# A change to a kernel

A Trainium2 kernel in Tile. Each change is traced through the code before it is run; then its result is given, and at the end why.

## The inputs

From the reference program:

~~~python
D_MODEL = 1024
BATCH = 1
SEQ = 512
DEPTH = 1
N_META = 16
CONV_WIDTH = D_MODEL
CONV_KERNEL = 31
RWKV_HEAD = 64
RWKV_HEADS = D_MODEL // RWKV_HEAD
RWKV_WIDTH = RWKV_HEADS * RWKV_HEAD
DECAY_LORA = 64
ICLR_LORA = 64
GATE_LORA = 160
D_FF = 2816
FFN_KERNEL = 3
ALPHA = (2.0 * DEPTH) ** 0.25
BETA = (8.0 * DEPTH) ** -0.25
LN_EPS = 1e-5
GN_EPS = 64e-5
N_RWKV_COLS = 3 * RWKV_WIDTH + DECAY_LORA + ICLR_LORA + GATE_LORA
N_IN = 2 * CONV_WIDTH + N_RWKV_COLS + 2 * D_MODEL
kernel_name = "hybrid_conformer_rwkv7_gated_deepnorm"
_first_inputs = setup_inputs
_narrow_inputs = setup_inputs
~~~

The reference program's inputs, by name, type and shape:

~~~text
x: float32 [1, 512, 1024]
meta_tokens: float32 [16, 1024]
ln_in_g: float32 [1024]
ln_in_b: float32 [1024]
w_in: float32 [1, 1024, 7456]
b_gate: float32 [1, 2048]
conv_dw: float32 [1, 31, 1024]
conv_dw_b: float32 [1, 1024]
conv_ln_g: float32 [1, 1024]
conv_ln_b: float32 [1, 1024]
w_conv_out: float32 [1, 1024, 1024]
rwkv_mu: float32 [1, 3360]
w0: float32 [1, 1024]
w_decay_up: float32 [1, 64, 1024]
a0: float32 [1, 1024]
a_up: float32 [1, 64, 1024]
g_up: float32 [1, 160, 1024]
k_k: float32 [1, 1024]
k_a: float32 [1, 1024]
r_k: float32 [1, 16, 64]
lnx_g: float32 [1, 1024]
lnx_b: float32 [1, 1024]
w_rwkv_out: float32 [1, 1024, 1024]
w_o: float32 [1, 1024, 1024]
ln1_g: float32 [1, 1024]
ln1_b: float32 [1, 1024]
ffn_up: float32 [1, 1024, 5632]
ffn_dw: float32 [1, 3, 5632]
ffn_down: float32 [1, 2816, 1024]
ln2_g: float32 [1, 1024]
ln2_b: float32 [1, 1024]
~~~

## The kernel

This version passes the check below. Parts that the changes do not touch are left out, as marked.

~~~python
from contextlib import ExitStack
import numpy as np
import concourse.bass as bass
import concourse.tile as tile
from concourse import mybir
from concourse.masks import make_identity
from concourse._compat import with_exitstack
F32 = mybir.dt.float32
F32R = mybir.dt.float32r
AF = mybir.ActivationFunctionType
ALU = mybir.AluOpType
PSUM = bass.MemoryType.PSUM
DRAM = bass.MemoryType.DRAM
P = 128
D = 1024
NK = D // P
SEQ = 512
NMETA = 16
T = SEQ + NMETA
HD = 64
NH = 16
NCH = 9
OFF = 64 - NMETA
DFF = 2816
NF = DFF // P
KC = 31
Q0 = 14
NQ = T - Q0
HALF = ((0, 272), (272, 528))
QH = ((14, 272), (272, 528))
C_RW = 2048
C_R, C_K, C_V = C_RW, C_RW + 1024, C_RW + 2048
C_LORA = C_RW + 3072
C_GA = C_LORA + 288
C_GB = C_GA + 1024
ALPHA = 2.0 ** 0.25
LN_EPS = 1e-5
GN_EPS = 64e-5
EXPM05 = float(np.exp(-0.5))
BACK = 3000
GATES = (2, 2, 2)
UPW = 4
@with_exitstack
def hybrid_block(ctx: ExitStack, tc: tile.TileContext, a, out, dbg=None):
    nc = tc.nc
    V, S, G, TE = nc.vector, nc.scalar, nc.gpsimd, nc.tensor
    def dump(name, ap):
        if dbg is not None and name in dbg:
            nc.sync.dma_start(out=dbg[name], in_=ap)
    def pool(stack, name, side, **kw):
        return stack.enter_context(tc.tile_pool(name=name, bufs=1, side=side, reuse_waits="tile", **kw))
    front = tc.high_priority
    def back():
        return tc.high_priority(offset=-BACK)
    def behind(ins, first, why):
        tc.add_manual_dep(ins.ins, first.ins.name, mybir.DependencyInfo(mybir.DependencyClass.NoSync,
                                                                mybir.DependencyReason.DATA), reason=why)
    cp = pool(ctx, "const", "left")
    dr = ctx.enter_context(tc.tile_pool(name="scratch", bufs=1, space=DRAM))
    ctx_w, ctx_h, ctx_ps = ExitStack(), ExitStack(), ExitStack()
    wp = pool(ctx_w, "weights", "left")
    hp = pool(ctx_h, "hpool", "left")
    psp = pool(ctx_ps, "ps", "left", space=PSUM)
    def bank(tag, bufs):
        return psp.tile([P, 512], F32, name="ps_" + tag, tag=tag, bufs=bufs)
    gbank = lambda: bank("g", 3)
    xbank = lambda: bank("x", 2)
    abank = lambda: bank("a", 2)
    mbank = lambda: bank("m", 1)
    ident = cp.tile([P, P], F32, name="ident")
    make_identity(nc, ident)
    eps_ln = cp.tile([P, 1], F32, name="eps_ln")
    G.memset(eps_ln, LN_EPS)
    eps_gn = cp.tile([P, 1], F32, name="eps_gn")
    G.memset(eps_gn, GN_EPS)
    ones_d = cp.tile([P, P], F32, name="ones_d")
    G.memset(ones_d, 1.0 / D)
    bones = cp.tile([P, P], F32, name="bones")
# ... lines 79 to 81 left out
    e2 = cp.tile([P, 2], F32, name="e2")
# ... lines 83 to 85 left out
    cmask = cp.tile([P, P], F32, name="cmask")
    G.memset(cmask, 1.0)
    for r0 in (0, 64):
        G.affine_select(out=cmask[r0:r0 + 64, 0:64], in_=cmask[r0:r0 + 64, 0:64], pattern=[[1, 64]],
                        compare_op=ALU.is_gt, fill=0.0, base=0, channel_multiplier=-1)
        G.affine_select(out=cmask[r0:r0 + 64, 64:128], in_=cmask[r0:r0 + 64, 64:128], pattern=[[1, 64]],
                        compare_op=ALU.is_ge, fill=0.0, base=0, channel_multiplier=-1)
    smask = cp.tile([P, NCH, 65], F32, name="smask")
    G.memset(smask, 1.0)
    G.memset(smask[:, :, 0:1], 0.0)
    w0_init = cp.tile([64, 16], F32, name="w0_init")
    V.tensor_tensor(out=w0_init, in0=ident[0:64, 0:16], in1=ident[0:64, 16:32], op=ALU.add)
    V.tensor_tensor(out=w0_init, in0=w0_init, in1=ident[0:64, 32:48], op=ALU.add)
    V.tensor_tensor(out=w0_init, in0=w0_init, in1=ident[0:64, 48:64], op=ALU.add)
    prm = cp.tile([P, 128 + 27 + 31 * 8 + 3 * 44], F32, name="prm")
    names = ["ln_in_g", "ln_in_b", "w0", "a0", "k_k", "k_a", "r_k", "lnx_g", "lnx_b", "conv_dw_b",
             "conv_ln_g", "conv_ln_b", "ln1_g", "ln1_b"]
    col = {n: 8 * i for i, n in enumerate(names)}
    C_BG, C_MU, C_CW, C_FW = 112, 128, 155, 155 + 248
    hhi = hp.tile([P, NK, T], F32R, name="hhi")
    hlo = hp.tile([P, NK, T], F32R, name="hlo")
    def pcol(c, j=0, n=1):
        return prm[:, c + j:c + j + n]
    def par(name, j):
        return prm[:, col[name] + j:col[name] + j + 1]
    def split(dst_hi, dst_lo, src, hi_engine="s"):
        if hi_engine == "s":
            S.copy(out=dst_hi, in_=src)
        else:
            V.tensor_copy(out=dst_hi, in_=src)
        V.tensor_tensor(out=dst_lo, in0=src, in1=dst_hi.bitcast(F32), op=ALU.subtract)
    def wload(dram, c0, nk=NK, wpool=None, tag="w", bufs=2):
        wpool = wpool or wp
        with front():
            raw = wpool.tile([P, nk, P], F32, name=tag + "r", tag=tag + "r", bufs=2)
            nc.sync.dma_start(out=raw, in_=dram[:, c0:c0 + P].rearrange("(k p) n -> p k n", p=P))
            hi = wpool.tile([P, nk, P], F32R, name=tag + "h", tag=tag + "h", bufs=bufs)
            lo = wpool.tile([P, nk, P], F32R, name=tag + "l", tag=tag + "l", bufs=bufs)
            split(hi, lo, raw)
        return hi, lo
    def gemm(ps, w, xh, xl, sl, nk=NK):
        wh, wl = w
        for k in range(nk):
            TE.matmul(ps, wh[:, k, :], xh(k, sl), start=(k == 0), stop=False)
            TE.matmul(ps, wl[:, k, :], xh(k, sl), start=False, stop=False)
            TE.matmul(ps, wh[:, k, :], xl(k, sl), start=False, stop=(k == nk - 1))
    hh = lambda k, sl: hhi[:, k, sl]
    hl = lambda k, sl: hlo[:, k, sl]
    w_in = a["w_in"][0]
    with tc.tile_pool(name="start", bufs=1, side="right", reuse_waits="tile") as st:
        xt = []
        for i in range(5):
            n = NMETA if i == 0 else P
            x_t = st.tile([P, D], F32, name=f"x_t{i}")
            src = a["meta_tokens"] if i == 0 else a["x"][0, (i - 1) * P:i * P, :]
            nc.sync.dma_start(out=x_t[:n], in_=src)
            xt.append((x_t, n))
        rows = [st.tile([P, P], F32, name=f"prow{i}") for i in range(6)]
        for n, c in col.items():
            src = a[n].rearrange("(r p) -> r p", p=P) if len(a[n].shape) == 1 else \
                (a[n][0].rearrange("(r q) n -> r (q n)", q=2) if n == "r_k" else
                 a[n][0].rearrange("(r p) -> r p", p=P))
            G.dma_start(out=rows[0][c:c + 8, :], in_=src)
        G.dma_start(out=rows[0][112:128, :], in_=a["b_gate"][0].rearrange("(r p) -> r p", p=P))
        mu = a["rwkv_mu"][0]
        G.memset(rows[1], 0.0)
        G.dma_start(out=rows[1][0:26, :], in_=mu[0:3328].rearrange("(r p) -> r p", p=P))
        G.dma_start(out=rows[1][26:27, 0:32], in_=mu[3328:3360].rearrange("(r p) -> r p", p=32))
        cw = a["conv_dw"][0].rearrange("j (c p) -> (j c) p", p=P)
        G.dma_start(out=rows[2], in_=cw[0:128])
        G.dma_start(out=rows[3][0:120, :], in_=cw[128:248])
        fw = a["ffn_dw"][0].rearrange("j (c p) -> (j c) p", p=P)
        G.dma_start(out=rows[4][0:88, :], in_=fw[0:88])
        G.dma_start(out=rows[5][0:44, :], in_=fw[88:132])
        c0 = 0
        for r, n in zip(rows, (128, 27, 128, 120, 88, 44)):
            pt = mbank()
            TE.transpose(pt[:, 0:n], r[0:n, :], ident[0:n, 0:n])
            V.tensor_copy(out=prm[:, c0:c0 + n], in_=pt[:, 0:n])
            c0 += n
        for x_t, n in xt:
            stt = st.tile([P, 2, 6], F32, name="stt", bufs=2)
            for i in range(2):
                V.bn_stats(out=stt[:n, i, :], in_=x_t[:n, 512 * i:512 * i + 512])
            mv = st.tile([P, 2], F32, name="mv", bufs=2)
            V.bn_aggr(out=mv[:n], in_=stt[:n])
            rs = st.tile([P, 1], F32, name="rs", bufs=2)
            S.activation(out=rs[:n], in_=mv[:n, 1:2], func=AF.Sqrt, bias=eps_ln[:n])
            V.reciprocal(out=rs[:n], in_=rs[:n])
            V.tensor_scalar(out=x_t[:n], in0=x_t[:n], scalar1=mv[:n, 0:1], scalar2=rs[:n],
                            op0=ALU.subtract, op1=ALU.mult)
        for hf, (t0, t1) in enumerate(HALF):
            for c in range(NK):
                pt = gbank()
                cols = 0
                for x_t, n in (xt[0:3] if hf == 0 else xt[3:5]):
                    TE.transpose(pt[:, cols:cols + n], x_t[0:n, c * P:(c + 1) * P], ident[0:n, 0:n])
                    cols += n
                hf_t = st.tile([P, 272], F32, name="hf_t", bufs=3)
                S.activation(out=hf_t[:, :cols], in_=pt[:, :cols], func=AF.Identity,
                             scale=par("ln_in_g", c), bias=par("ln_in_b", c))
                split(hhi[:, c, t0:t1], hlo[:, c, t0:t1], hf_t[:, :cols], "v")
        dump("hhi", hhi.bitcast(F32))
        dump("hlo", hlo.bitcast(F32))
    drv = cp.tile([P, 8 * 7 + 27 + 248 + 16], F32, name="drv")
    D_NKK, D_HKK, D_HKA, D_FKA, D_HW0, D_HA0 = (8 * i for i in range(6))
    D_OMU, D_HCW, D_HBG = 56, 83, 331
    def dcol(c, j=0, n=1):
        return drv[:, c + j:c + j + n]
    def derive(dst, src, n, mul, add=0.0):
        V.tensor_scalar(out=drv[:, dst:dst + n], in0=prm[:, src:src + n], scalar1=mul, scalar2=add,
                        op0=ALU.mult, op1=ALU.add)
    derive(D_OMU, C_MU, 27, -1.0, 1.0)
    derive(D_NKK, col["k_k"], 8, -1.0)
    derive(D_HKK, col["k_k"], 8, 0.5)
    derive(D_HKA, col["k_a"], 8, 0.5)
    derive(D_FKA, col["k_a"], 8, -0.5, 1.0)
    derive(D_HW0, col["w0"], 8, 0.5)
    derive(D_HA0, col["a0"], 8, 0.5)
# ... lines 205 to 208 left out
    ra = pool(ctx_a1, "proj", "right")
    c_dr = dr.tile([NK, P, NQ], F32, name="c_dr")
    o_dr = dr.tile([NK, P, NQ], F32, name="o_dr")
    g_dr = dr.tile([2 * NK, P, NQ], F32, name="g_dr")
    ya_dr = dr.tile([NK, P, NQ], F32, name="ya_dr")
    def shifted_gemm(dst, off, w, mi, rows=P):
        G.memset(dst[:, 0:off + 1], 0.0)
        for t0, t1 in HALF:
# ... lines 217 to 226 left out
    lx = ra.tile([P, T], F32, name="lx")
    lg0 = sp.tile([P, T], F32, name="lg0")
    lg1 = sp.tile([32, T], F32, name="lg1")
    for i, (dst, rows_) in enumerate(((lx, P), (lg0, P), (lg1, 32))):
        shifted_gemm(dst, 0, wload(w_in, C_LORA + P * i), 24 + i, rows_)
    S.activation(out=lx[0:64, :], in_=lx[0:64, :], func=AF.Tanh)
    for t_ in (lg0, lg1):
        S.activation(out=t_, in_=t_, func=AF.Tanh, scale=0.5)
        V.tensor_scalar(out=t_, in0=t_, scalar1=0.5, scalar2=0.5, op0=ALU.mult, op1=ALU.add)
    def rkv(p):
        k = ra.tile([P, OFF + T], F32, name="k", bufs=2)
        v = ra.tile([P, 64 + OFF + T], F32, name="v", bufs=2)
        r = ra.tile([P, OFF + T], F32, name="r", bufs=2)
        for i, (dst, c, off) in enumerate(((k, C_K, OFF), (v, C_V, OFF + 64), (r, C_R, OFF))):
            shifted_gemm(dst, off, wload(w_in, c + P * p), p + (8, 16, 0)[i])
        return r, k, v
    def prep(p, r, k, v):
        wup = ra.tile([P, P], F32, name="wup", bufs=2)
        nc.sync.dma_start(out=wup[0:64, :], in_=a["w_decay_up"][0, :, P * p:P * p + P])
        nc.sync.dma_start(out=wup[64:128, :], in_=a["a_up"][0, :, P * p:P * p + P])
        E = ra.tile([P, NCH, 65], F32, name="E")
        cum = ra.tile([P, NCH, 65], F32, name="cum")
        Ei = ra.tile([P, NCH, 65], F32, name="Ei")
        th = ra.tile([P, OFF + T], F32, name="th")
        G.memset(E, 0.0)
        G.memset(th[:, 0:OFF], 0.0)
        for hf, (t0, t1) in enumerate(HALF):
# ... lines 254 to 268 left out
        V.tensor_scalar(out=E[:, :, 1:65], in0=E[:, :, 1:65], scalar1=-0.5 * EXPM05, scalar2=-0.5 * EXPM05,
                        op0=ALU.mult, op1=ALU.add)
        V.tensor_tensor_scan(out=cum.rearrange("p c t -> p (c t)"), data0=smask.rearrange("p c t -> p (c t)"),
                             data1=E.rearrange("p c t -> p (c t)"), initial=0.0, op0=ALU.mult, op1=ALU.add)
        S.activation(out=E, in_=cum, func=AF.Exp)
        S.activation(out=Ei, in_=cum, func=AF.Exp, scale=-1.0)
        lc = sp.tile([P, NCH], F32, name="lc", bufs=4)
        V.tensor_copy(out=lc, in_=E[:, :, 64])
        AR = sp.tile([P, NCH, P], F32, name="AR", bufs=2)
        BK = ra.tile([P, NCH, P], F32, name="BK", bufs=1)
        c3 = lambda x: x.rearrange("p (c t) -> p c t", t=64)
        r3, k3, th3 = c3(r), c3(k), c3(th)
        V.scalar_tensor_tensor(out=AR[:, :, 0:64], in0=k3, scalar=dcol(D_NKK, p), in1=E[:, :, 0:64],
                               op0=ALU.mult, op1=ALU.mult)
        V.tensor_tensor(out=AR[:, :, 64:128], in0=r3, in1=E[:, :, 1:65], op=ALU.mult)
        V.scalar_tensor_tensor(out=BK[:, :, 0:64], in0=th3, scalar=1.0, in1=k3, op0=ALU.add, op1=ALU.mult)
        V.scalar_tensor_tensor(out=BK[:, :, 0:64], in0=BK[:, :, 0:64], scalar=dcol(D_HKK, p),
                               in1=Ei[:, :, 1:65], op0=ALU.mult, op1=ALU.mult)
        sq = ra.tile([P, OFF + T], F32, name="sq", tag="tmp", bufs=2)
        S.activation(out=sq, in_=k, func=AF.Square, scale=par("k_k", p))
        S.activation(out=th, in_=th, func=AF.Identity, scale=dcol(D_HKA, p), bias=dcol(D_FKA, p))
        V.tensor_tensor(out=BK[:, :, 64:128], in0=k3, in1=th3, op=ALU.mult)
        rk = ra.tile([P, OFF + T], F32, name="rk", tag="tmp", bufs=2)
        V.scalar_tensor_tensor(out=c3(rk), in0=r3, scalar=par("r_k", p), in1=BK[:, :, 64:128],
                               op0=ALU.mult, op1=ALU.mult)
        V.tensor_tensor(out=BK[:, :, 64:128], in0=BK[:, :, 64:128], in1=Ei[:, :, 1:65], op=ALU.mult)
# ... lines 295 to 298 left out
        nsc = ra.tile([P, NCH, 2], F32, name="nsc", bufs=2)
        G.memset(nsc[64:128], 1.0)
        V.tensor_scalar(out=nsc[0:64, 0, :], in0=pm[0:64, 0:2], scalar1=1e-24, scalar2=None, op0=ALU.max)
        V.tensor_scalar(out=nsc[0:64, 1:9:2, :], in0=pm[0:64, 2:10].rearrange("p (c h) -> p c h", h=2),
                        scalar1=1e-24, scalar2=None, op0=ALU.max)
        V.tensor_scalar(out=nsc[0:64, 2:9:2, :], in0=pm[64:128, 2:10].rearrange("p (c h) -> p c h", h=2),
                        scalar1=1e-24, scalar2=None, op0=ALU.max)
        V.reciprocal(out=nsc[0:64], in_=nsc[0:64])
        bv = sp.tile([P, NQ], F32, name="bv", bufs=4)
        for t0, t1 in QH:
# ... lines 309 to 313 left out
        Gt = sp.tile([P, 2, NCH, P], F32, name="Gt", bufs=2)
# ... lines 315 to 324 left out
        BT = sp.tile([P, NCH, P], F32, name="BT", bufs=2)
        UV = sp.tile([P, NCH, P], F32, name="UV", bufs=2)
        for c0, c1 in ((0, 1), (1, 5), (5, 9)):
# ... lines 328 to 340 left out
    a21 = sp.tile([P, 8, P], F32, name="a21")
    t22 = sp.tile([P, 8, P], F32, name="t22")
    G.memset(a21, 0.0)
    G.memset(t22, 0.0)
    def solve(prs):
        dA = dr.tile([32, 64, 64], F32, name="dA", bufs=2)
        dA0 = dr.tile([4, 16, 16], F32, name="dA0", bufs=2)
        dT = dr.tile([2, 32, 32, 32], F32, name="dT", bufs=2)
        dT0 = dr.tile([64, 16], F32, name="dT0", bufs=2)
# ... lines 350 to 354 left out
        L = sp.tile([P, 32, 32], F32, name="L")
        W = sp.tile([P, 16, 32], F32, name="W")
        L0 = sp.tile([64, 16, 16], F32, name="L0")
        W0 = sp.tile([64, 16], F32, name="W0")
        a21s = sp.tile([P, 8, 32], F32, name="a21s", tag="s22")
# ... lines 360 to 375 left out
        S.copy(out=W0, in_=w0_init)
# ... lines 377 to 379 left out
        tmp = sp.tile([P, 160], F32, name="stmp")
# ... lines 381 to 393 left out
        G.dma_start(out=dT0, in_=W0)
# ... lines 395 to 398 left out
        t11 = sp.tile([P, 8, 32], F32, name="t11")
        t22s = sp.tile([P, 8, 32], F32, name="t22s", tag="s22")
# ... lines 401 to 409 left out
        t11n = sp.tile([P, 8, 32], F32, name="t11n")
        V.transpose(out=t11n.rearrange("p u t -> p (u t)"), in_=t11.rearrange("p u t -> p (u t)"))
        for i in range(4):
            S.copy(out=t22[32 * i:32 * i + 32, :, 32 * i:32 * i + 32], in_=t22s[32 * i:32 * i + 32])
        pt = abank()
        for u in range(8):
            TE.matmul(pt[:, 32 * u:32 * u + 32], a21[:, u, :], t11n[:, u, :], start=True, stop=True)
        pp = sp.tile([P, 8, 32], F32, name="pp", tag="t11")
        S.copy(out=pp, in_=pt[:, 0:256].rearrange("p (u t) -> p u t", t=32))
# ... lines 419 to 424 left out
    def chain(prs):
        Y = sp.tile([P, 5, 2 * P], F32, name="Y")
        G.memset(Y[0:64, 0, :], 0.0)
        for pr in prs:
            pr["S"] = sp.tile([P, P], F32, name="S0", bufs=2)
            G.memset(pr["S"], 0.0)
        mm = lambda o, l, r, start: TE.matmul(o, l, r, start=start, stop=True, skip_group_check=True)
        for c in range(NCH):
            for i, pr in enumerate(prs):
                X = xbank()
                Gt, UV, St = pr["G"], pr["UV"], pr["S"]
                if c > 0:
                    TE.matmul(X[:, 0:P], pr["AR"][:, c, :], St, start=True, stop=False, skip_group_check=True)
                for h in range(2):
                    hs = slice(64 * h, 64 * h + 64)
                    mm(X[0:64, hs], Gt[64:128, h, c, 0:64], UV[64:128, c, hs], c == 0 and h == 0)
                R = sp.tile([64, P], F32, name="R", bufs=3)
                S.copy(out=R, in_=X[0:64, 0:P])
                for h in range(2):
                    hs = slice(64 * h, 64 * h + 64)
                    mm(X[0:64, P + 64 * h:P + 64 * h + 64], Gt[0:64, h, c, 0:64], R[:, hs], False)
                S.copy(out=UV[0:64, c, :], in_=X[0:64, P:2 * P])
                for h in range(2):
                    hs = slice(64 * h, 64 * h + 64)
                    mm(X[64:128, hs], Gt[:, h, c, 64:128], UV[:, c, hs], c == 0 and h == 0)
                y0 = 0 if c % 2 == 1 else 64
                if c < NCH - 1:
                    mm(X[:, 2 * P:3 * P], pr["BT"][:, c, :], UV[:, c, :], False)
                    if c > 0:
                        SL = sp.tile([P, P], F32, name="SL", bufs=2)
                        S.activation(out=SL, in_=St, func=AF.Copy, scale=pr["lc"][:, c:c + 1])
                    for h in range(2):
                        hs = slice(64 * h, 64 * h + 64)
                        xs = X[hs, 2 * P + 64 * h:2 * P + 64 * h + 64]
                        if c > 0:
                            V.scalar_tensor_tensor(out=St[hs, hs], in0=xs, scalar=pr["lc"][hs, c:c + 1],
                                                   in1=SL[hs, hs], op0=ALU.mult, op1=ALU.add)
                        else:
                            V.tensor_scalar(out=St[hs, hs], in0=xs, scalar1=pr["lc"][hs, c:c + 1], scalar2=None,
                                            op0=ALU.mult)
                S.copy(out=Y[y0:y0 + 64, (c + 1) // 2, P * i:P * i + P], in_=X[64:128, 0:P])
        return Y
    def finish(prs, Y):
        yv = Y.rearrange("p s (h n) -> p (s h) n", n=HD)
        ng = 5 * 4
        mean = sp.tile([P, ng], F32, name="gmean")
        V.tensor_reduce(out=mean, in_=yv, axis=mybir.AxisListType.X, op=ALU.add)
        V.tensor_scalar(out=mean, in0=mean, scalar1=1.0 / HD, scalar2=None, op0=ALU.mult)
        V.tensor_tensor(out=yv, in0=yv, in1=mean.unsqueeze(2).broadcast_to([P, ng, HD]), op=ALU.subtract)
        ysq = sp.tile([P, ng, HD], F32, name="ysq")
        S.activation(out=ysq, in_=yv, func=AF.Square)
        var = sp.tile([P, ng], F32, name="gvar")
        V.tensor_reduce(out=var, in_=ysq, axis=mybir.AxisListType.X, op=ALU.add)
        S.activation(out=var, in_=var, func=AF.Sqrt, scale=1.0 / HD, bias=eps_gn)
        V.reciprocal(out=var, in_=var)
        V.tensor_tensor(out=yv, in0=yv, in1=var.unsqueeze(2).broadcast_to([P, ng, HD]), op=ALU.mult)
        for i, pr in enumerate(prs):
            p = pr["p"]
            pt = abank()
            for s in range(1, 5):
                TE.transpose(pt[:, P * (s - 1):P * s], Y[:, s, P * i:P * i + P], ident)
            pm = mbank()
            TE.transpose(pm[:, 0:32], Y[96:128, 0, P * i:P * i + P], ident[96:128, 96:128])
            gup = sp.tile([P, 2, P], F32, name="gup", bufs=2)
            nc.sync.dma_start(out=gup[:, 0, :], in_=a["g_up"][0, 0:128, P * p:P * p + P])
            nc.sync.dma_start(out=gup[0:32, 1, :], in_=a["g_up"][0, 128:160, P * p:P * p + P])
            on = sp.tile([P, NQ], F32, name="on")
            S.activation(out=on[:, 0:2], in_=pm[:, 30:32], func=AF.Identity, scale=par("lnx_g", p),
                         bias=par("lnx_b", p))
            S.activation(out=on[:, 2:NQ], in_=pt, func=AF.Identity, scale=par("lnx_g", p), bias=par("lnx_b", p))
            V.tensor_tensor(out=on, in0=on, in1=pr["bv"], op=ALU.add)
            for t0, t1 in QH:
                pg = mbank()
                n = t1 - t0
                TE.matmul(pg[:, :n], gup[:, 0, :], lg0[:, t0:t1], start=True, stop=False)
                TE.matmul(pg[:, :n], gup[0:32, 1, :], lg1[:, t0:t1], start=False, stop=True)
                V.tensor_tensor(out=on[:, t0 - Q0:t1 - Q0], in0=pg[:, :n], in1=on[:, t0 - Q0:t1 - Q0], op=ALU.mult)
            nc.sync.dma_start(out=o_dr[p], in_=on)
    def glu_conv(j, after):
        w2 = wload(w_in, 1024 + P * j)
        w1 = wload(w_in, P * j)
        cpad = ra.tile([P, KC - 1 + T], F32, name="cpad", bufs=2)
        G.memset(cpad[:, 0:KC - 1], 0.0)
        sg = ra.tile([P, T], F32, name="sg", tag="tmp", bufs=2)
        for t0, t1 in HALF:
            n = t1 - t0
            pt = gbank()
            gemm(pt[:, :n], w2, hh, hl, slice(t0, t1))
            with front():
                S.activation(out=sg[:, t0:t1], in_=pt[:, :n], func=AF.Tanh, scale=0.5)
        for t0, t1 in HALF:
            n = t1 - t0
            pt = gbank()
            gemm(pt[:, :n], w1, hh, hl, slice(t0, t1))
            with front():
                V.scalar_tensor_tensor(out=cpad[:, KC - 1 + t0:KC - 1 + t1], in0=sg[:, t0:t1], scalar=1.0,
                                       in1=pt[:, :n], op0=ALU.add, op1=ALU.mult)
        with back():
            acc = ra.tile([P, NQ], F32, name="cacc", bufs=2)
            S.activation(out=acc, in_=cpad[:, Q0:Q0 + NQ], func=AF.Identity, scale=dcol(D_HCW, j),
                         bias=par("conv_dw_b", j))
            for i in range(1, KC):
                ins = V.scalar_tensor_tensor(out=acc, in0=cpad[:, Q0 + i:Q0 + i + NQ], scalar=dcol(D_HCW, 8 * i + j),
                                       in1=acc, op0=ALU.mult, op1=ALU.add)
                if i == 1:
                    behind(ins, after, "convolution behind the substitution")
            nc.sync.dma_start(out=c_dr[j], in_=acc)
    def gate(j):
        w = wload(w_in, C_GA + P * j)
        gt = sp.tile([P, NQ], F32, name="gt", bufs=2)
        for t0, t1 in QH:
            pt = gbank()
            n = t1 - t0
            gemm(pt[:, :n], w, hh, hl, slice(t0, t1))
            with front():
                S.activation(out=gt[:, t0 - Q0:t1 - Q0], in_=pt[:, :n], func=AF.Tanh, scale=0.5,
                             bias=dcol(D_HBG, j))
        nc.sync.dma_start(out=g_dr[j], in_=gt)
    qsl = [(slice(t0 - Q0, t1 - Q0), t1 - t0) for t0, t1 in QH]
    raw = {p: rkv(p) for p in (0, 1)}
    gates = list(range(16))
    for g in range(4):
        prs = [prep(p, *raw.pop(p)) for p in (2 * g, 2 * g + 1)]
        last = solve(prs)
        Y = chain(prs)
        finish(prs, Y)
        for j in (2 * g, 2 * g + 1):
# ... lines 552 to 562 left out
    zt = lambda dt, name: rb.tile([P, NQ], dt, name=name, tag="z", bufs=17)
    cs = []
    csum = rb.tile([P, NQ], F32, name="csum")
# ... lines 566 to 573 left out
    qsum = rb.tile([P, NQ], F32, name="qsum")
    rstd = rb.tile([P, NQ], F32, name="rstd")
# ... lines 576 to 582 left out
        S.activation(out=sq, in_=cs[j], func=AF.Square)
# ... lines 584 to 588 left out
        S.activation(out=rstd[:, sl], in_=pm[:, :n], func=AF.Sqrt, bias=eps_ln)
        V.reciprocal(out=rstd[:, sl], in_=rstd[:, sl])
    zh, zl = [], []
    for j in range(NK):
        V.tensor_tensor(out=cs[j], in0=cs[j], in1=rstd, op=ALU.mult)
        S.activation(out=cs[j], in_=cs[j], func=AF.Silu, scale=par("conv_ln_g", j), bias=par("conv_ln_b", j))
# ... lines 595 to 597 left out
    for j in range(NK):
        ga = rb.tile([P, NQ], F32, name="ga", bufs=2)
# ... lines 600 to 607 left out
        nc.sync.dma_start(out=ya_dr[j], in_=ga)
    ctx_b1.close()
    ctx_a2.close()
    ctx_b2, ctx_o, ctx_r = ExitStack(), ExitStack(), ExitStack()
    op = pool(ctx_o, "rout", "right")
    mp = pool(ctx_b2, "mix", "left")
    ot = lambda dt, name: op.tile([P, NQ], dt, name=name, tag="ot", bufs=16)
    yt = lambda dt, name: mp.tile([P, NQ], dt, name=name, tag="yt", bufs=16)
    oh, ol, yh, yl = [], [], [], []
    for j in range(NK):
        o_t = op.tile([P, NQ], F32, name="o_t", bufs=2)
# ... lines 619 to 622 left out
    for j in range(NK):
        gb_ = op.tile([P, NQ], F32, name="gb_", bufs=2)
        nc.sync.dma_start(out=gb_, in_=g_dr[8 + j])
        ya = op.tile([P, NQ], F32, name="ya", bufs=2)
# ... lines 627 to 630 left out
        for sl, n in qsl:
# ... lines 632 to 638 left out
            V.scalar_tensor_tensor(out=yl[j][:, sl], in0=ya[:, sl], scalar=0.5, in1=yh[j][:, sl].bitcast(F32),
                                   op0=ALU.mult, op1=ALU.subtract)
    ctx_o.close()
    rp = pool(ctx_r, "resid", "right")
    h1h = rp.tile([P, NK, NQ], F32R, name="h1h")
    h1l = rp.tile([P, NK, NQ], F32R, name="h1l")
    ctx_f = ExitStack()
    fw = pool(ctx_f, "upw", "right")
    for (t0, t1), (sl, n) in zip(QH, qsl):
        pm, pv = abank(), abank()
        xs = []
        for j in range(NK):
# ... lines 651 to 653 left out
            x1 = mp.tile([P, 258], F32, name="x1", tag="x1", bufs=10)[:, :n]
# ... lines 655 to 661 left out
        with front():
            for j in range(NK):
                V.tensor_tensor(out=xs[j], in0=xs[j], in1=pm[:, :n], op=ALU.subtract)
                sq = mp.tile([P, 258], F32, name="xsq", bufs=2)[:, :n]
                S.activation(out=sq, in_=xs[j], func=AF.Square)
                TE.matmul(pv[:, :n], ones_d, sq, start=(j == 0), stop=(j == NK - 1))
            rs1 = mp.tile([P, 258], F32, name="rs1")[:, :n]
# ... lines 669 to 674 left out
    dump("h1", h1h.bitcast(F32))
    fl = ExitStack()
    ctx_b2.close()
    ctx_h.close()
    ctx_w.close()
    fp = pool(fl, "ffn", "left")
    hidh = fp.tile([P, NF, SEQ], F32R, name="hidh")
    hidl = fp.tile([P, NF, SEQ], F32R, name="hidl")
    res = fp.tile([P, 4, D], F32, name="res")
    ctx_u = ExitStack()
    up = pool(ctx_u, "up", "left")
    def up_block(js):
        us = {}
        ws = [(j, i) for j in js for i in range(2)]
        wt = {x: wload(a["ffn_up"][0], DFF * x[1] + P * x[0], wpool=fw, tag="u", bufs=UPW) for x in ws}
        pu = {x: up.tile([P, NQ], F32, name="pu", bufs=UPW) for x in ws}
        for sl, n in qsl:
            for x in ws:
                pt = gbank()
                gemm(pt[:, :n], wt[x], lambda k, s: h1h[:, k, s], lambda k, s: h1l[:, k, s], sl)
                with front():
                    S.copy(out=pu[x][:, sl], in_=pt[:, :n])
        for j, i in ws:
            m = NF * i + j
            u = up.tile([P, SEQ], F32, name="u", bufs=3)
            p_ = pu[(j, i)]
            V.tensor_scalar(out=u, in0=p_[:, 0:SEQ], scalar1=pcol(C_FW, m), scalar2=None, op0=ALU.mult)
            for t in (1, 2):
                V.scalar_tensor_tensor(out=u, in0=p_[:, t:t + SEQ], scalar=pcol(C_FW, 44 * t + m), in1=u,
                                       op0=ALU.mult, op1=ALU.add)
            us[i] = u
            if i == 1:
                S.activation(out=us[1], in_=us[1], func=AF.Silu)
                V.tensor_tensor(out=us[0], in0=us[0], in1=us[1], op=ALU.mult)
                split(hidh[:, j, :], hidl[:, j, :], us[0])
    up_block([0, 1])
    for j in range(2, NF):
        up_block([j])
        if j < 2 + NK:
            c = j - 2
            h1 = up.tile([P, SEQ], F32, name="u", tag="u", bufs=3)
# ... lines 716 to 719 left out
            V.tensor_copy(out=res[:, :, P * c:P * c + P], in_=pt.rearrange("p (t x) -> p t x", x=P))
    ctx_u.close()
    ctx_f.close()
    ctx_r.close()
    ctx_ps.close()
    dn = pool(fl, "down", "right")
    psf = pool(fl, "psf", "left", space=PSUM)
    g2 = dn.tile([P, D], F32, name="g2")
    b2 = dn.tile([P, D], F32, name="b2")
    nc.sync.dma_start(out=g2, in_=a["ln2_g"][0].partition_broadcast(P))
    nc.sync.dma_start(out=b2, in_=a["ln2_b"][0].partition_broadcast(P))
    acc = [[psf.tile([P, 512], F32, name="psf", tag="f", bufs=8) for _ in range(2)] for _ in range(4)]
    wd = []
    for k in range(NF):
        with front():
            raw_w = dn.tile([P, D], F32, name="dwr", bufs=3)
            nc.sync.dma_start(out=raw_w, in_=a["ffn_down"][0, P * k:P * k + P, :])
            wh = dn.tile([P, D], F32R, name="dwh", bufs=4)
            wl = dn.tile([P, D], F32R, name="dwl", bufs=4)
            split(wh, wl, raw_w)
        wd.append((wh, wl))
    def down(k, t):
        ts = slice(P * t, P * t + P)
        for d in range(2):
            ds = slice(512 * d, 512 * d + 512)
            TE.matmul(acc[t][d], hidh[:, k, ts], wd[k][0][:, ds], start=(k == 0), stop=False)
            TE.matmul(acc[t][d], hidl[:, k, ts], wd[k][0][:, ds], start=False, stop=False)
            TE.matmul(acc[t][d], hidh[:, k, ts], wd[k][1][:, ds], start=False, stop=(k == NF - 1))
    for k in range(NF - 4):
        for t in range(4):
            down(k, t)
    for t in range(4):
        for k in range(NF - 4, NF):
            down(k, t)
        x2 = dn.tile([P, D], F32, name="x2", bufs=2)
        st2 = dn.tile([P, 2, 6], F32, name="st2", bufs=2)
        for d in range(2):
            ds = slice(512 * d, 512 * d + 512)
            V.scalar_tensor_tensor(out=x2[:, ds], in0=res[:, t, ds], scalar=ALPHA, in1=acc[t][d],
                                   op0=ALU.mult, op1=ALU.add)
            V.bn_stats(out=st2[:, d, :], in_=x2[:, ds])
        mv2 = dn.tile([P, 2], F32, name="mv2", bufs=2)
        V.bn_aggr(out=mv2, in_=st2)
        rs2 = dn.tile([P, 1], F32, name="rs2", bufs=2)
        S.activation(out=rs2, in_=mv2[:, 1:2], func=AF.Sqrt, bias=eps_ln)
        V.reciprocal(out=rs2, in_=rs2)
        V.tensor_scalar(out=x2, in0=x2, scalar1=mv2[:, 0:1], scalar2=rs2, op0=ALU.subtract, op1=ALU.mult)
        V.tensor_tensor(out=x2, in0=x2, in1=g2, op=ALU.mult)
        V.tensor_tensor(out=x2, in0=x2, in1=b2, op=ALU.add)
        nc.sync.dma_start(out=out[0, P * t:P * t + P, :], in_=x2)
    fl.close()
_INS = ["x", "meta_tokens", "ln_in_g", "ln_in_b", "w_in", "b_gate", "conv_dw", "conv_dw_b", "conv_ln_g",
        "conv_ln_b", "w_conv_out", "rwkv_mu", "w0", "w_decay_up", "a0", "a_up", "g_up", "k_k", "k_a", "r_k",
        "lnx_g", "lnx_b", "w_rwkv_out", "w_o", "ln1_g", "ln1_b", "ffn_up", "ffn_dw", "ffn_down", "ln2_g", "ln2_b"]
def kernel(**inputs):
    import concourse.bacc as bacc
# ... lines 776 to 778 left out
    for name in _INS:
        v = np.ascontiguousarray(inputs[name])
        arrays[f"in_{name}_dram"] = v
        aps[name] = nc.dram_tensor(f"in_{name}_dram", v.shape, mybir.dt.from_np(v.dtype), kind="ExternalInput").ap()
    out = nc.dram_tensor("out_0_dram", (1, SEQ, D), F32, kind="ExternalOutput").ap()
# ... lines 784 to 788 left out
~~~

## The check

Each version is built for the chip and then run in the instruction-level simulator with its race detector on. The run must end, and the outputs must be finite and agree with the reference within bounds. A version can fail by a data race, a semaphore race, a deadlock, NaN or inf, wrong values, a read of memory that it has not written, or a refusal by the build. The simulator fills memory that was never written with NaN and refuses most reads of bytes that still belong to an earlier tile. Tile gives a tile its slot at its first write; tiles of one tag take their slots in the order in which the code first writes them, while other ready work may be reordered; a deadlock over slots is found when the kernel is built.

## Change 1, to the kernel above

~~~diff
--- before.py
+++ after.py
@@ -38,8 +38,8 @@
 GN_EPS = 64e-5
 EXPM05 = float(np.exp(-0.5))
 BACK = 3000
-GATES = (2, 2, 2)
-UPW = 4
+GATES = (1, 1, 2)
+GLU = ((0, 1, 2), (3, 4, 5), (6, 7), ())
 @with_exitstack
 def hybrid_block(ctx: ExitStack, tc: tile.TileContext, a, out, dbg=None):
     nc = tc.nc
@@ -98,10 +98,10 @@
     V.tensor_tensor(out=w0_init, in0=w0_init, in1=ident[0:64, 32:48], op=ALU.add)
     V.tensor_tensor(out=w0_init, in0=w0_init, in1=ident[0:64, 48:64], op=ALU.add)
     prm = cp.tile([P, 128 + 27 + 31 * 8 + 3 * 44], F32, name="prm")
-    names = ["ln_in_g", "ln_in_b", "w0", "a0", "k_k", "k_a", "r_k", "lnx_g", "lnx_b", "conv_dw_b",
+    names = ["w0", "a0", "k_k", "k_a", "r_k", "lnx_g", "lnx_b", "conv_dw_b",
              "conv_ln_g", "conv_ln_b", "ln1_g", "ln1_b"]
-    col = {n: 8 * i for i, n in enumerate(names)}
-    C_BG, C_MU, C_CW, C_FW = 112, 128, 155, 155 + 248
+    col = {n: 43 + 8 * i for i, n in enumerate(names)}
+    C_MU, C_BG, C_CW, C_FW = 16, 139, 155, 155 + 248
     hhi = hp.tile([P, NK, T], F32R, name="hhi")
     hlo = hp.tile([P, NK, T], F32R, name="hlo")
     def pcol(c, j=0, n=1):
@@ -114,15 +114,17 @@
         else:
             V.tensor_copy(out=dst_hi, in_=src)
         V.tensor_tensor(out=dst_lo, in0=src, in1=dst_hi.bitcast(F32), op=ALU.subtract)
-    def wload(dram, c0, nk=NK, wpool=None, tag="w", bufs=2):
+    def wsplit(raw_ap, shape, wpool):
         wpool = wpool or wp
         with front():
-            raw = wpool.tile([P, nk, P], F32, name=tag + "r", tag=tag + "r", bufs=2)
-            nc.sync.dma_start(out=raw, in_=dram[:, c0:c0 + P].rearrange("(k p) n -> p k n", p=P))
-            hi = wpool.tile([P, nk, P], F32R, name=tag + "h", tag=tag + "h", bufs=bufs)
-            lo = wpool.tile([P, nk, P], F32R, name=tag + "l", tag=tag + "l", bufs=bufs)
+            raw = wp.tile(shape, F32, name="wr", tag="wr", bufs=2)
+            nc.sync.dma_start(out=raw, in_=raw_ap)
+            hi = wpool.tile(shape, F32R, name="wh", tag="wh", bufs=2)
+            lo = wpool.tile(shape, F32R, name="wl", tag="wl", bufs=2)
             split(hi, lo, raw)
         return hi, lo
+    def wload(dram, c0, wpool=None):
+        return wsplit(dram[:, c0:c0 + P].rearrange("(k p) n -> p k n", p=P), [P, NK, P], wpool)
     def gemm(ps, w, xh, xl, sl, nk=NK):
         wh, wl = w
         for k in range(nk):
@@ -132,61 +134,6 @@
     hh = lambda k, sl: hhi[:, k, sl]
     hl = lambda k, sl: hlo[:, k, sl]
     w_in = a["w_in"][0]
-    with tc.tile_pool(name="start", bufs=1, side="right", reuse_waits="tile") as st:
-        xt = []
-        for i in range(5):
-            n = NMETA if i == 0 else P
-            x_t = st.tile([P, D], F32, name=f"x_t{i}")
-            src = a["meta_tokens"] if i == 0 else a["x"][0, (i - 1) * P:i * P, :]
-            nc.sync.dma_start(out=x_t[:n], in_=src)
-            xt.append((x_t, n))
-        rows = [st.tile([P, P], F32, name=f"prow{i}") for i in range(6)]
-        for n, c in col.items():
-            src = a[n].rearrange("(r p) -> r p", p=P) if len(a[n].shape) == 1 else \
-                (a[n][0].rearrange("(r q) n -> r (q n)", q=2) if n == "r_k" else
-                 a[n][0].rearrange("(r p) -> r p", p=P))
-            G.dma_start(out=rows[0][c:c + 8, :], in_=src)
-        G.dma_start(out=rows[0][112:128, :], in_=a["b_gate"][0].rearrange("(r p) -> r p", p=P))
-        mu = a["rwkv_mu"][0]
-        G.memset(rows[1], 0.0)
-        G.dma_start(out=rows[1][0:26, :], in_=mu[0:3328].rearrange("(r p) -> r p", p=P))
-        G.dma_start(out=rows[1][26:27, 0:32], in_=mu[3328:3360].rearrange("(r p) -> r p", p=32))
-        cw = a["conv_dw"][0].rearrange("j (c p) -> (j c) p", p=P)
-        G.dma_start(out=rows[2], in_=cw[0:128])
-        G.dma_start(out=rows[3][0:120, :], in_=cw[128:248])
-        fw = a["ffn_dw"][0].rearrange("j (c p) -> (j c) p", p=P)
-        G.dma_start(out=rows[4][0:88, :], in_=fw[0:88])
-        G.dma_start(out=rows[5][0:44, :], in_=fw[88:132])
-        c0 = 0
-        for r, n in zip(rows, (128, 27, 128, 120, 88, 44)):
-            pt = mbank()
-            TE.transpose(pt[:, 0:n], r[0:n, :], ident[0:n, 0:n])
-            V.tensor_copy(out=prm[:, c0:c0 + n], in_=pt[:, 0:n])
-            c0 += n
-        for x_t, n in xt:
-            stt = st.tile([P, 2, 6], F32, name="stt", bufs=2)
-            for i in range(2):
-                V.bn_stats(out=stt[:n, i, :], in_=x_t[:n, 512 * i:512 * i + 512])
-            mv = st.tile([P, 2], F32, name="mv", bufs=2)
-            V.bn_aggr(out=mv[:n], in_=stt[:n])
-            rs = st.tile([P, 1], F32, name="rs", bufs=2)
-            S.activation(out=rs[:n], in_=mv[:n, 1:2], func=AF.Sqrt, bias=eps_ln[:n])
-            V.reciprocal(out=rs[:n], in_=rs[:n])
-            V.tensor_scalar(out=x_t[:n], in0=x_t[:n], scalar1=mv[:n, 0:1], scalar2=rs[:n],
-                            op0=ALU.subtract, op1=ALU.mult)
-        for hf, (t0, t1) in enumerate(HALF):
-            for c in range(NK):
-                pt = gbank()
-                cols = 0
-                for x_t, n in (xt[0:3] if hf == 0 else xt[3:5]):
-                    TE.transpose(pt[:, cols:cols + n], x_t[0:n, c * P:(c + 1) * P], ident[0:n, 0:n])
-                    cols += n
-                hf_t = st.tile([P, 272], F32, name="hf_t", bufs=3)
-                S.activation(out=hf_t[:, :cols], in_=pt[:, :cols], func=AF.Identity,
-                             scale=par("ln_in_g", c), bias=par("ln_in_b", c))
-                split(hhi[:, c, t0:t1], hlo[:, c, t0:t1], hf_t[:, :cols], "v")
-        dump("hhi", hhi.bitcast(F32))
-        dump("hlo", hlo.bitcast(F32))
     drv = cp.tile([P, 8 * 7 + 27 + 248 + 16], F32, name="drv")
     D_NKK, D_HKK, D_HKA, D_FKA, D_HW0, D_HA0 = (8 * i for i in range(6))
     D_OMU, D_HCW, D_HBG = 56, 83, 331
@@ -195,7 +142,70 @@
     def derive(dst, src, n, mul, add=0.0):
         V.tensor_scalar(out=drv[:, dst:dst + n], in0=prm[:, src:src + n], scalar1=mul, scalar2=add,
                         op0=ALU.mult, op1=ALU.add)
-    derive(D_OMU, C_MU, 27, -1.0, 1.0)
+    with tc.tile_pool(name="start", bufs=1, side="right", reuse_waits="tile") as st:
+        prow = [st.tile([P, P], F32, name=f"prow{i}") for i in range(6)]
+        with front():
+            xt = []
+            for i in range(5):
+                n = NMETA if i == 0 else P
+                x_t = st.tile([P, D], F32, name=f"x_t{i}")
+                src = a["meta_tokens"] if i == 0 else a["x"][0, (i - 1) * P:i * P, :]
+                nc.sync.dma_start(out=x_t[:n], in_=src)
+                xt.append((x_t, n))
+            vec = lambda n: (a[n] if len(a[n].shape) == 1 else a[n][0]).rearrange("(r p) -> r p", p=P)
+            mu = a["rwkv_mu"][0]
+            nc.scalar.dma_start(out=prow[0][0:8, :], in_=vec("ln_in_g"))
+            nc.scalar.dma_start(out=prow[0][8:16, :], in_=vec("ln_in_b"))
+            nc.scalar.dma_start(out=prow[0][16:42, :], in_=mu[0:3328].rearrange("(r p) -> r p", p=P))
+            nc.scalar.dma_start(out=prow[0][42:43, 0:32], in_=mu[3328:3360].rearrange("(r p) -> r p", p=32))
+            nc.scalar.dma_start(out=prow[0][42:43, 32:128], in_=mu[3232:3328].rearrange("(r p) -> r p", p=96))
+        for i, n in enumerate(names):
+            src = a[n][0].rearrange("(r q) n -> r (q n)", q=2) if n == "r_k" else vec(n)
+            G.dma_start(out=prow[1][8 * i:8 * i + 8, :], in_=src)
+        G.dma_start(out=prow[1][96:112, :], in_=vec("b_gate"))
+        cw = a["conv_dw"][0].rearrange("j (c p) -> (j c) p", p=P)
+        G.dma_start(out=prow[2], in_=cw[0:128])
+        G.dma_start(out=prow[3][0:120, :], in_=cw[128:248])
+        fw = a["ffn_dw"][0].rearrange("j (c p) -> (j c) p", p=P)
+        G.dma_start(out=prow[4][0:88, :], in_=fw[0:88])
+        G.dma_start(out=prow[5][0:44, :], in_=fw[88:132])
+        def load_params(i, c0, n):
+            pt = mbank()
+            TE.transpose(pt[:, 0:n], prow[i][0:n, :], ident[0:n, 0:n])
+            V.tensor_copy(out=prm[:, c0:c0 + n], in_=pt[:, 0:n])
+        with front():
+            load_params(0, 0, 43)
+            for hf, (t0, t1) in enumerate(HALF):
+                xs = xt[0:3] if hf == 0 else xt[3:5]
+                for x_t, n in xs:
+                    stt = st.tile([P, 2, 6], F32, name="stt", bufs=2)
+                    for i in range(2):
+                        V.bn_stats(out=stt[:n, i, :], in_=x_t[:n, 512 * i:512 * i + 512])
+                    mv = st.tile([P, 2], F32, name="mv", bufs=2)
+                    V.bn_aggr(out=mv[:n], in_=stt[:n])
+                    rs = st.tile([P, 1], F32, name="rs", bufs=2)
+                    S.activation(out=rs[:n], in_=mv[:n, 1:2], func=AF.Sqrt, bias=eps_ln[:n])
+                    V.reciprocal(out=rs[:n], in_=rs[:n])
+                    V.tensor_scalar(out=x_t[:n], in0=x_t[:n], scalar1=mv[:n, 0:1], scalar2=rs[:n],
+                                    op0=ALU.subtract, op1=ALU.mult)
+                for c in range(NK):
+                    pt = gbank()
+                    cols = 0
+                    for x_t, n in xs:
+                        TE.transpose(pt[:, cols:cols + n], x_t[0:n, c * P:(c + 1) * P], ident[0:n, 0:n])
+                        cols += n
+                    hf_t = st.tile([P, 272], F32, name="hf_t", bufs=3)
+                    S.activation(out=hf_t[:, :cols], in_=pt[:, :cols], func=AF.Identity,
+                                 scale=prm[:, c:c + 1], bias=prm[:, 8 + c:9 + c])
+                    split(hhi[:, c, t0:t1], hlo[:, c, t0:t1], hf_t[:, :cols], "v")
+                if hf == 0:
+                    derive(D_OMU, C_MU, 27, -1.0, 1.0)
+        c0 = 43
+        for i, n in ((1, 112), (2, 128), (3, 120), (4, 88), (5, 44)):
+            load_params(i, c0, n)
+            c0 += n
+        dump("hhi", hhi.bitcast(F32))
+        dump("hlo", hlo.bitcast(F32))
     derive(D_NKK, col["k_k"], 8, -1.0)
     derive(D_HKK, col["k_k"], 8, 0.5)
     derive(D_HKA, col["k_a"], 8, 0.5)
@@ -503,24 +513,23 @@
     def glu_conv(j, after):
         w2 = wload(w_in, 1024 + P * j)
         w1 = wload(w_in, P * j)
-        cpad = ra.tile([P, KC - 1 + T], F32, name="cpad", bufs=2)
+        cpad = ra.tile([P, KC - 1 + T], F32, name="cpad", bufs=3)
         G.memset(cpad[:, 0:KC - 1], 0.0)
-        sg = ra.tile([P, T], F32, name="sg", tag="tmp", bufs=2)
         for t0, t1 in HALF:
             n = t1 - t0
             pt = gbank()
             gemm(pt[:, :n], w2, hh, hl, slice(t0, t1))
             with front():
-                S.activation(out=sg[:, t0:t1], in_=pt[:, :n], func=AF.Tanh, scale=0.5)
+                S.activation(out=cpad[:, KC - 1 + t0:KC - 1 + t1], in_=pt[:, :n], func=AF.Tanh, scale=0.5)
         for t0, t1 in HALF:
             n = t1 - t0
             pt = gbank()
             gemm(pt[:, :n], w1, hh, hl, slice(t0, t1))
             with front():
-                V.scalar_tensor_tensor(out=cpad[:, KC - 1 + t0:KC - 1 + t1], in0=sg[:, t0:t1], scalar=1.0,
-                                       in1=pt[:, :n], op0=ALU.add, op1=ALU.mult)
+                c_ = cpad[:, KC - 1 + t0:KC - 1 + t1]
+                V.scalar_tensor_tensor(out=c_, in0=c_, scalar=1.0, in1=pt[:, :n], op0=ALU.add, op1=ALU.mult)
         with back():
-            acc = ra.tile([P, NQ], F32, name="cacc", bufs=2)
+            acc = ra.tile([P, NQ], F32, name="cacc", bufs=1)
             S.activation(out=acc, in_=cpad[:, Q0:Q0 + NQ], func=AF.Identity, scale=dcol(D_HCW, j),
                          bias=par("conv_dw_b", j))
             for i in range(1, KC):
@@ -548,7 +557,7 @@
         last = solve(prs)
         Y = chain(prs)
         finish(prs, Y)
-        for j in (2 * g, 2 * g + 1):
+        for j in GLU[g]:
             glu_conv(j, last)
         if g < 3:
             for p in (2 * g + 2, 2 * g + 3):
@@ -608,9 +617,9 @@
         nc.sync.dma_start(out=ya_dr[j], in_=ga)
     ctx_b1.close()
     ctx_a2.close()
-    ctx_b2, ctx_o, ctx_r = ExitStack(), ExitStack(), ExitStack()
-    op = pool(ctx_o, "rout", "right")
-    mp = pool(ctx_b2, "mix", "left")
+    ctx_b2, ctx_o = ExitStack(), ExitStack()
+    op = pool(ctx_o, "rout", "left")
+    mp = pool(ctx_b2, "mix", "right")
     ot = lambda dt, name: op.tile([P, NQ], dt, name=name, tag="ot", bufs=16)
     yt = lambda dt, name: mp.tile([P, NQ], dt, name=name, tag="yt", bufs=16)
     oh, ol, yh, yl = [], [], [], []
@@ -639,11 +648,9 @@
             V.scalar_tensor_tensor(out=yl[j][:, sl], in0=ya[:, sl], scalar=0.5, in1=yh[j][:, sl].bitcast(F32),
                                    op0=ALU.mult, op1=ALU.subtract)
     ctx_o.close()
-    rp = pool(ctx_r, "resid", "right")
-    h1h = rp.tile([P, NK, NQ], F32R, name="h1h")
-    h1l = rp.tile([P, NK, NQ], F32R, name="h1l")
+    h1h, h1l = hhi[:, :, Q0:T], hlo[:, :, Q0:T]
     ctx_f = ExitStack()
-    fw = pool(ctx_f, "upw", "right")
+    fw = pool(ctx_f, "upw", "left")
     for (t0, t1), (sl, n) in zip(QH, qsl):
         pm, pv = abank(), abank()
         xs = []
@@ -675,19 +682,17 @@
     dump("h1", h1h.bitcast(F32))
     fl = ExitStack()
     ctx_b2.close()
-    ctx_h.close()
-    ctx_w.close()
-    fp = pool(fl, "ffn", "left")
+    fp = pool(fl, "ffn", "right")
     hidh = fp.tile([P, NF, SEQ], F32R, name="hidh")
     hidl = fp.tile([P, NF, SEQ], F32R, name="hidl")
     res = fp.tile([P, 4, D], F32, name="res")
     ctx_u = ExitStack()
-    up = pool(ctx_u, "up", "left")
+    up = pool(ctx_u, "up", "right")
     def up_block(js):
         us = {}
         ws = [(j, i) for j in js for i in range(2)]
-        wt = {x: wload(a["ffn_up"][0], DFF * x[1] + P * x[0], wpool=fw, tag="u", bufs=UPW) for x in ws}
-        pu = {x: up.tile([P, NQ], F32, name="pu", bufs=UPW) for x in ws}
+        wt = {x: wload(a["ffn_up"][0], DFF * x[1] + P * x[0], fw if x[1] else wp) for x in ws}
+        pu = {x: up.tile([P, NQ], F32, name="pu", bufs=4) for x in ws}
         for sl, n in qsl:
             for x in ws:
                 pt = gbank()
@@ -719,41 +724,31 @@
                 TE.transpose(pt[:, P * t:P * t + P], h1[:, P * t:P * t + P], ident)
             V.tensor_copy(out=res[:, :, P * c:P * c + P], in_=pt.rearrange("p (t x) -> p t x", x=P))
     ctx_u.close()
-    ctx_f.close()
-    ctx_r.close()
     ctx_ps.close()
     dn = pool(fl, "down", "right")
     psf = pool(fl, "psf", "left", space=PSUM)
     g2 = dn.tile([P, D], F32, name="g2")
     b2 = dn.tile([P, D], F32, name="b2")
-    nc.sync.dma_start(out=g2, in_=a["ln2_g"][0].partition_broadcast(P))
-    nc.sync.dma_start(out=b2, in_=a["ln2_b"][0].partition_broadcast(P))
+    nc.scalar.dma_start(out=g2, in_=a["ln2_g"][0].partition_broadcast(P))
+    nc.scalar.dma_start(out=b2, in_=a["ln2_b"][0].partition_broadcast(P))
     acc = [[psf.tile([P, 512], F32, name="psf", tag="f", bufs=8) for _ in range(2)] for _ in range(4)]
-    wd = []
-    for k in range(NF):
-        with front():
-            raw_w = dn.tile([P, D], F32, name="dwr", bufs=3)
-            nc.sync.dma_start(out=raw_w, in_=a["ffn_down"][0, P * k:P * k + P, :])
-            wh = dn.tile([P, D], F32R, name="dwh", bufs=4)
-            wl = dn.tile([P, D], F32R, name="dwl", bufs=4)
-            split(wh, wl, raw_w)
-        wd.append((wh, wl))
-    def down(k, t):
+    wd = [wsplit(a["ffn_down"][0, P * k:P * k + P, :], [P, D], fw if k % 2 else wp) for k in range(NF)]
+    def down(k, t, d):
         ts = slice(P * t, P * t + P)
-        for d in range(2):
-            ds = slice(512 * d, 512 * d + 512)
-            TE.matmul(acc[t][d], hidh[:, k, ts], wd[k][0][:, ds], start=(k == 0), stop=False)
-            TE.matmul(acc[t][d], hidl[:, k, ts], wd[k][0][:, ds], start=False, stop=False)
-            TE.matmul(acc[t][d], hidh[:, k, ts], wd[k][1][:, ds], start=False, stop=(k == NF - 1))
+        ds = slice(512 * d, 512 * d + 512)
+        TE.matmul(acc[t][d], hidh[:, k, ts], wd[k][0][:, ds], start=(k == 0), stop=False)
+        TE.matmul(acc[t][d], hidl[:, k, ts], wd[k][0][:, ds], start=False, stop=False)
+        TE.matmul(acc[t][d], hidh[:, k, ts], wd[k][1][:, ds], start=False, stop=(k == NF - 1))
     for k in range(NF - 4):
         for t in range(4):
-            down(k, t)
+            for d in range(2):
+                down(k, t, d)
     for t in range(4):
-        for k in range(NF - 4, NF):
-            down(k, t)
         x2 = dn.tile([P, D], F32, name="x2", bufs=2)
         st2 = dn.tile([P, 2, 6], F32, name="st2", bufs=2)
         for d in range(2):
+            for k in range(NF - 4, NF):
+                down(k, t, d)
             ds = slice(512 * d, 512 * d + 512)
             V.scalar_tensor_tensor(out=x2[:, ds], in0=res[:, t, ds], scalar=ALPHA, in1=acc[t][d],
                                    op0=ALU.mult, op1=ALU.add)
@@ -763,11 +758,17 @@
         rs2 = dn.tile([P, 1], F32, name="rs2", bufs=2)
         S.activation(out=rs2, in_=mv2[:, 1:2], func=AF.Sqrt, bias=eps_ln)
         V.reciprocal(out=rs2, in_=rs2)
-        V.tensor_scalar(out=x2, in0=x2, scalar1=mv2[:, 0:1], scalar2=rs2, op0=ALU.subtract, op1=ALU.mult)
-        V.tensor_tensor(out=x2, in0=x2, in1=g2, op=ALU.mult)
-        V.tensor_tensor(out=x2, in0=x2, in1=b2, op=ALU.add)
-        nc.sync.dma_start(out=out[0, P * t:P * t + P, :], in_=x2)
+        for d in range(2):
+            ds = slice(512 * d, 512 * d + 512)
+            V.scalar_tensor_tensor(out=x2[:, ds], in0=x2[:, ds], scalar=mv2[:, 0:1], in1=g2[:, ds],
+                                   op0=ALU.subtract, op1=ALU.mult)
+            V.scalar_tensor_tensor(out=x2[:, ds], in0=x2[:, ds], scalar=rs2, in1=b2[:, ds],
+                                   op0=ALU.mult, op1=ALU.add)
+            nc.sync.dma_start(out=out[0, P * t:P * t + P, ds], in_=x2[:, ds])
     fl.close()
+    ctx_f.close()
+    ctx_h.close()
+    ctx_w.close()
 _INS = ["x", "meta_tokens", "ln_in_g", "ln_in_b", "w_in", "b_gate", "conv_dw", "conv_dw_b", "conv_ln_g",
         "conv_ln_b", "w_conv_out", "rwkv_mu", "w0", "w_decay_up", "a0", "a_up", "g_up", "k_k", "k_a", "r_k",
         "lnx_g", "lnx_b", "w_rwkv_out", "w_o", "ln1_g", "ln1_b", "ffn_up", "ffn_dw", "ffn_down", "ln2_g", "ln2_b"]
~~~

### Trace

1. The hunks in diff order.
- Constants: `GATES` becomes (1, 1, 2), `UPW` goes, `GLU` is added.
- `prm` columns: `ln_in_g`/`ln_in_b` at 0..15, mu at 16, names from 43, `C_BG` at 139.
- `wsplit`: raw always in `wp` tag "wr" (2 slots); hi/lo in `wpool`, tags "wh"/"wl" (2 slots each).
- Start block: moved below `drv`; `prow[0]` is loaded by ScalarE DMAs; the memset goes; normalisation runs per half.
- `glu_conv`: `sg` goes, the gate is written into `cpad` (3 slots), `cacc` has 1 slot.
- Main loop: `for j in GLU[g]`.
- Pools "rout" and "mix" swap sides; `h1h`/`h1l` become views of `hhi`/`hlo`; "upw" moves left.
- "ffn" and "up" move right; `hp`, `wp`, `fw` stay open to the end.
- Down projection: weights through `wsplit`, `g2`/`b2` on the ScalarE queue, tail loop reordered, final norm rewritten.

2. Do the `prm` columns line up? `prow[0]` has 8 + 8 + 26 + 1 = 43 rows, copied to columns 0..42. Twelve names give 96 rows, so columns 43..138; `b_gate` rows 96..111 land at 139..154, matching `C_BG`. `c0` runs 43, 155, 283, 403, 491, 535. `C_CW` = 155, `C_FW` = 403, and the width 128 + 27 + 248 + 132 = 535 agrees.

3. Does the removed memset leave a hole in `prow[0]`? Row 42 gets columns 0:32 from `mu[3328:3360]` and 32:128 from `mu[3232:3328]`, 96 elements. All 43 rows read by the transpose are written. The filler belongs to mu column 26, used with `rows_` = 32 for `lg1`; that use sits in left-out lines of `shifted_gemm`. The ScalarE DMAs are plain fp32 copies with no cast, which the Trainium skill, "DMA: Bandwidth & Descriptors", lists as an HWDGE use from ACT. `derive(D_OMU, ...)` reads columns 16..42 after `load_params(0, 0, 43)`, and `drv` is now defined above it.

4. Is anything lost with the dropped names? `par("ln_in_g")` is replaced by `prm[:, c:c + 1]` and `prm[:, 8 + c:9 + c]`. `UPW` and the `tag=` argument leave with their printed uses. Some of the remaining `wload` calls and the consumer of `GATES` are in left-out lines. `GATES` summed to 6 and now sums to 4; where the rest of the 16 gates run is not printed.

5. `glu_conv`. `GLU` covers j = 0..7 once each. The Tanh writes `cpad[:, 30 + t0:30 + t1]` for both halves, then the in-place `scalar_tensor_tensor` forms (tanh + 1) · `pt` on the identical range, with one PSUM input. Columns 0:30 are memset. With `cacc` at one slot, acc j+1 waits for the DMA `c_dr[j]`, which depends only on acc j. Three calls in a group use three `cpad` slots. Group 1's first `cpad` waits on conv 0, which waits on `last` of group 0, earlier in the code, so the chain runs forward.

6. Does the alias `h1h = hhi[:, :, Q0:T]` overwrite data still needed? Its width is 528 − 14 = 514 = `NQ`. Half 0 writes `hhi` columns 14..271 and half 1 writes 272..527, the same ranges as `QH`. The residual read and the writes are in left-out lines. Tile tracks accesses on the tile, and gates and projections precede this point in the code. The printed ranges of the two halves are disjoint.

7. Pool order per side. Left: const, weights, hpool, scan (closed), rout (closed), upw; closed as `ctx_f`, `ctx_h`, `ctx_w`, the reverse of opening. Right: mix closes, ffn opens, up opens and closes, down opens. PSUM: `ctx_ps.close()` precedes `psf` with 8 banks.

8. Space in the feed-forward phase, per partition. const: `ident`, `ones_d`, `bones`, `cmask` 2048; `smask` 2340; `prm` 2140; `drv` 1548 (387 columns: 56 + 27 + 248 + 16 is 347, so 1388); small tiles under 500; about 8.5 KB. `wp` 6 × 4096 = 24576. `hp` 2 × 16896 = 33792. `fw` 4 × 4096 = 16384. `fp` 2 × 45056 + 16384 = 106496. The sum is about 189,750. With "up": `pu` 4 × 2056 + `u` 3 × 2048 = 14368, giving about 204,100. With "down": `g2`, `b2` 8192, `x2` 8192, small statistics, giving about 206,400. The Trainium skill, "SBUF — State Buffer", gives about 208 KiB usable, 212,992 bytes, so roughly 6.5 KB stays free. In the projection phase `sg` shared tag "tmp" and frees nothing; `cpad` adds 2232 bytes and `cacc` returns 2056, a growth of 176 bytes. While "mix" is open, `fw` adds 16 KB where "rout" was closed and "resid" no longer exists.

9. Slots in `up_block([0, 1])`. `ws` = (0,0), (0,1), (1,0), (1,1). Two go to `wp` and two to `fw`, so each of "wh"/"wl" needs exactly 2 slots per pool, and all four stay live over both `qsl` passes. They fit. Raw tiles use 2 slots, each freed by its own split, which needs only a free hi/lo slot. Later blocks take one slot per pool and wait on matmuls of earlier blocks.

10. Slots in the down projection. `wd[k]` goes to `wp` for even k and `fw` for odd k. Shape [128, 1024] is 4096 bytes, the same as [128, 8, 128]. `wd[0]` waits on up-block readers, earlier in the code. `wd[4]` takes a `wp` slot freed after the 8 × 3 matmuls of k = 0. In the tail k = 18, 19, 20, 21 are all live across t: 18 and 20 in `wp`, 19 and 21 in `fw`, exactly 2 + 2. `wd[20]` needs k = 16 finished and `wd[21]` needs k = 17, both in the first loop (`range(18)`). The splits stand in the code before the matmuls that free them, as a tag order only; the matmuls of k = 0 depend on `wd[0]`, `hidh`, `hidl` and PSUM, none behind `wd[4]`'s split. Raw slot for k + 2 frees at split k. The shared "wr" tag also serves the up weights, all written earlier, so no wait points backward.

11. Accumulation. Each `acc[t][d]` owns a bank; `start` is at k = 0 and `stop` on the third matmul of k = 21, which now falls just before the read of `acc[t][d]`. All 22 k are covered per (t, d).

12. Final norm. First (x2 − mean) · g2, then that · rs2 + b2, which equals (x − mean) · rstd · g + b. All SBUF inputs start at partition 0. The two DMAs write disjoint 512-column halves of each output row block, covering 1024 columns.

13. Weighing. No printed line shows a fault. Two tight points are the exact 2 + 2 slot fit of the down tail, closed by `fw if k % 2 else wp` with `range(NF - 4, NF)`, and the feed-forward space margin near 6.5 KB. The riskiest new access is the write of layer-norm output into `hhi`/`hlo`, kept apart per half by `hhi[:, :, Q0:T]` matching `QH`. Remaining exposure is space in phases whose totals cannot be formed and the unprinted gate loop. The version is expected to pass.

Verdict before the run: it passes the check (chance of passing: 66 in 100).

### Result

The version passed the check.

## Why change 1 passed

A near version read memory that it had not written, or went out of bounds:

~~~text
RuntimeError: Attempt to read data for sbuf tensor prm_101 (id: 15) accessed memory that's uninitialized
~~~

From that version to this one:

~~~diff
--- before.py
+++ after.py
@@ -200,5 +200,12 @@
                     split(hhi[:, c, t0:t1], hlo[:, c, t0:t1], hf_t[:, :cols], "v")
                 if hf == 0:
-                    derive(D_NKK, col["k_k"], 8, -1.0)
+                    derive(D_OMU, C_MU, 27, -1.0, 1.0)
+        c0 = 43
+        for i, n in ((1, 112), (2, 128), (3, 120), (4, 88), (5, 44)):
+            load_params(i, c0, n)
+            c0 += n
+        dump("hhi", hhi.bitcast(F32))
+        dump("hlo", hlo.bitcast(F32))
+    derive(D_NKK, col["k_k"], 8, -1.0)
     derive(D_HKK, col["k_k"], 8, 0.5)
     derive(D_HKA, col["k_a"], 8, 0.5)
~~~

The easiest place to break was the fill of `prm`, now split in two. `load_params(0, 0, 43)` writes columns 0..42 early. The loop `for i, n in ((1, 112), (2, 128), (3, 120), (4, 88), (5, 44))` writes 43..534 later (43 + 492 = 535).

The rule comes from the check and the message: a `tensor_scalar` read, such as the one in `derive`, of SBUF bytes with no earlier write in the code is refused. Inside the half loop, `prm` is read only at columns 0..15 and, by `derive(D_OMU, C_MU, 27, -1.0, 1.0)`, at 16..42, all in the early part. `derive(D_NKK, col["k_k"], 8, -1.0)` reads columns 59..66 (43 + 8 × 2), and it stands after the loop.

The near version had that `D_NKK` line under `if hf == 0:` and lacked the loop; the diff shows no other hunk, so the loop stood nowhere else, and columns 43..534, among them 59..66, had no write from it. The message names only `prm_101`, not the instruction; the `D_NKK` read is the first printed read of those columns in code order. That hunk also lacked the `D_OMU` line, likely leaving `drv` columns 56..82 unwritten; the message does not report this. Before the change, one loop over all six `rows` filled `prm` ahead of every `derive`. The simulator pass settles nothing about the chip.

The trace in hindsight. The forecast was right. Steps 2 and 3 decided it: `c0` reaches 535, and `D_OMU` reads columns already loaded. No step checked that `derive(D_NKK, ...)` and its followers stand after the second load loop, which is where the near version failed; step 13 named the `hhi` alias as riskiest instead. Step 8 wrote "`drv` 1548 (387 columns"; the true size is 347 columns, 1388 bytes, as corrected in the same line. Steps 3, 4 and 6 rested on left-out lines (`shifted_gemm`, the use of `GATES`, the `h1h` writes). The result settles those doubts for the check, along with space and the 2 + 2 slot fit.

To carry over. When the load of a parameter tile is split into an early and a late part, compute the column range of each reader and confirm that the part writing those columns stands before it in the code.
